# A change to a kernel

A Trainium2 kernel in Tile. Each change is traced through the code before it is run; then its result is given, and at the end why.

## The inputs

From the reference program:

~~~python
D_MODEL = 1024
BATCH = 1
SEQ = 128
DEPTH = 2
DEC_BATCH = 1
DEC_SEQ = 512
PAST_LEN = 128
GRID_W = 64
N_AB = (DEPTH + 1) // 2
N_C = DEPTH // 2
MLA_HEADS = 8
QK_NOPE_DIM = 64
QK_ROPE_DIM = 32
V_HEAD_DIM = 64
Q_LORA_RANK = 384
KV_LORA_RANK = 256
ROPE_BASE = 10000.0
ROPE_AXIS_DIM = QK_ROPE_DIM // 2
Q_BLOCK = 128
ATTN_SCALE = (QK_NOPE_DIM + QK_ROPE_DIM) ** -0.5
GMLP_GROUPS = 8
GMLP_CHUNK = 128
GMLP_WIDTH = D_MODEL // 2
GMLP_GROUP_DIM = GMLP_WIDTH // GMLP_GROUPS
QA_END = Q_LORA_RANK
KVA_END = QA_END + KV_LORA_RANK
KPE_END = KVA_END + QK_ROPE_DIM
IN_AB = KPE_END + 2 * GMLP_WIDTH
MIX_AB = MLA_HEADS * V_HEAD_DIM + GMLP_WIDTH
POOL_WINDOWS = (2, 4, 8, 16)
POOL_GROUP_DIM = D_MODEL // len(POOL_WINDOWS)
D_FF = 4 * D_MODEL
N_MOD = 6
EPS = 1e-6
kernel_name = 'hybrid_mla_gmlp_pool_diffusion_step'
_first_inputs = setup_inputs
_narrow_inputs = setup_inputs
~~~

The reference program's inputs, by name, type and shape:

~~~text
x_prompt: float32 [1, 128, 1024]
x_sample: float32 [1, 512, 1024]
cache_ckv: float32 [1, 1, 128, 256]
cache_kpe: float32 [1, 1, 128, 32]
c: float32 [1, 1024]
c_ctx: float32 [1024]
w_mod: float32 [2, 1024, 6144]
b_mod: float32 [2, 6144]
norm1_g: float32 [2, 1024]
norm2_g: float32 [2, 1024]
w_in_ab: float32 [1, 1024, 1696]
q_a_g: float32 [1, 384]
kv_a_g: float32 [1, 256]
w_q_b: float32 [1, 384, 768]
w_kv_b: float32 [1, 256, 1024]
gmlp_v_g: float32 [1, 512]
w_spatial: float32 [1, 8, 128, 128]
b_spatial: float32 [1, 8, 128]
w_out_ab: float32 [1, 1024, 1024]
w_pool: float32 [1, 4, 256, 256]
pool_scale: float32 [1, 1024]
w_ff1: float32 [2, 1024, 4096]
w_ff2: float32 [2, 4096, 1024]
final_g: float32 [1024]
~~~

## The kernel

This version passes the check below. Parts that the changes do not touch are left out, as marked.

~~~python
from contextlib import ExitStack
import numpy as np
import concourse.bass as bass
import concourse.tile as tile
from concourse import mybir
from concourse._compat import with_exitstack
from concourse.masks import make_identity
F32 = mybir.dt.float32
F32R = mybir.dt.float32r
AF = mybir.ActivationFunctionType
ALU = mybir.AluOpType
AX = mybir.AxisListType
PSUM = bass.MemoryType.PSUM
DRAM = bass.MemoryType.DRAM
D = 1024
KD = D // 128
NS, NP = 512, 128
T = NS + NP
NT = T // 128
NH = 8
NOPE, ROPE, VD = 64, 32, 64
RQ, RKV = 384, 256
GW = 512
FF = 4096
FB = 4
NFB = FF // (128 * FB)
PAST = 128
NKEY = PAST + T
EPS = 1e-6
SCALE = float((NOPE + ROPE) ** -0.5)
# ... lines 31 to 40 stand in the diff
KV_LAG = 1
KV_AT = {0: 0, 2: 3, 5: 6}
def segs(c):
    out = []
    if c[0] < NS:
        out.append((c[0], min(c[1], NS), 0))
    if c[1] > NS:
        out.append((max(c[0], NS), c[1], 1))
    return out
def run_gen(g):
    for _ in g:
        pass
class Background:
    def __init__(self):
        self.q = []
    def add(self, g):
        self.q.append(g)
    def step(self, n=1):
        while n > 0 and self.q:
            try:
                if next(self.q[0]) == "stop":
                    return
                n -= 1
            except StopIteration:
                self.q.pop(0)
    def drain(self):
        while self.q:
            self.step(1 << 30)
class Weights:
    def __init__(self, nc, raw):
        self.nc, self.raw = nc, raw
        self.items, self.loaded, self.done = [], 0, 0
        self.raw_live, self.raw_cap, self.tiles, self.live, self.cap = 0, RAWB, {}, 0, 0
        self.raws = {}
        self.slots = None
        self.caps = {}
        self.lo = nc.vector
        self.own = {}
# ... lines 79 to 81 left out
    def add(self, key, loads, size, use=None):
        self.items.append((key, loads, size, use))
    def loads(self):
        while self.loaded < len(self.items):
            key, loads, size, use = self.items[self.loaded]
            self.raw_cap = self.caps.get(key, self.raw_cap)
            if self.raw_live + len(loads) > self.raw_cap:
                return
            ts = []
            for src, shape in loads:
                t = self.raw.tile([128, 1024], F32, tag="raw", name="raw")
                n = int(np.prod(shape))
                v = t[:, 0:n]
                if len(shape) == 2:
                    v = v.rearrange("p (k n) -> p k n", k=shape[0])
                self.nc.sync.dma_start(out=v, in_=src)
                ts.append(t)
            self.raw_live += len(loads)
            self.raws[self.loaded] = ts
            self.loaded += 1
    def pump(self, n=1):
        if self.skip:
            self.skip = False
            return
        while n > 0 and self.done < len(self.items):
            key, loads, size, use = self.items[self.done]
            own = self.own.get(key)
            if use is None and own is None and self.live >= self.cap or key == self.hold:
                return
            self.loads()
            if self.done not in self.raws:
                return
            ts = self.raws.pop(self.done)
            if use is None:
                if own is None:
                    w = self.slots.tile([128, 2, 1024], F32R, tag="w", name="w")
                    self.live += 1
                else:
                    w = own()
                r = ts[0][:, 0:size]
                self.nc.scalar.activation(out=w[:, 0, 0:size], in_=r, func=AF.Copy)
                lo = self.nc.gpsimd if key[0] in self.slow else self.lo
                lo.tensor_tensor(
                    out=w[:, 1, 0:size], in0=r, in1=w[:, 0, 0:size].bitcast(F32), op=ALU.subtract
                )
                self.tiles[key] = w
                rest = None
            else:
                rest = use(ts)
            self.done += 1
            for f in self.later:
                f[0] -= 1
            self.flush(0)
            if rest:
                self.skip = False
                d = self.done
                self.pump()
                rest()
                self.skip = self.done > d
            self.used(len(loads))
            n -= 1
    def used(self, n):
        self.raw_live -= n
        self.loads()
    def flush(self, n=1 << 30):
        due = [f for f in self.later if f[0] <= n]
        self.later = [f for f in self.later if f[0] > n]
        for f in due:
            f[1]()
    def need(self, key):
        while key not in self.tiles:
            self.skip = False
            d = self.done
            self.pump(1)
            assert self.done > d, (key, self.items[self.done][0], self.live)
        return self.tiles[key]
    def free(self, key):
        del self.tiles[key]
        self.live -= key not in self.own
@with_exitstack
def body(ctx, tc, a):
    nc = tc.nc
    mm = nc.tensor.matmul
    act = nc.scalar.activation
    vec = nc.vector
    enter = ctx.enter_context
    enter(tc.manual_schedule())
    def pool(name, bufs, side=None, space=None):
# ... lines 170 to 172 left out
        if space is not None:
            kw["space"] = space
        s = ExitStack()
        p = s.enter_context(tc.tile_pool(name=name, bufs=bufs, **kw))
# ... lines 177 to 180 left out
    rawp, s_raw = pool("rawp", RAWB)
    sc, s_sc = pool("sc", 5)
    dr, s_dr = pool("dr", 1, space=DRAM)
    psa, s_psa = pool("psa", 1, space=PSUM)
    st = Weights(nc, rawp)
    bg = Background()
    def hl(hi, lo, src):
        act(out=hi, in_=src, func=AF.Copy)
        vec.tensor_tensor(out=lo, in0=src, in1=hi.bitcast(F32), op=ALU.subtract)
# ... lines 190 to 196 left out
    ones = const.tile([128, 1], F32, name="ones")
# ... lines 198 to 211 left out
    vec.tensor_scalar(out=sl, in0=sl, scalar1=1.0, scalar2=None, op0=ALU.add)
# ... lines 213 to 215 left out
    vec.tensor_tensor(out=cs[:, :, 0:2], in0=cvec, in1=sl, op=ALU.mult)
    modc = {}
# ... lines 218 to 235 left out
    def mod_end(l, g):
        ps = mod_ps.pop((l, g))
        row = sc.tile([128, 512], F32, tag="modrow", name="modrow", bufs=1)
# ... lines 239 to 254 left out
        modc[l, j] = m
# ... lines 256 to 273 left out
    mod0_row = sc.tile([128, 512], F32, tag="modrow", name="mod0_row", bufs=1)
# ... lines 275 to 281 left out
        ps = mod0_ps[:, half]
# ... lines 283 to 294 left out
    def mod0_cols(f, p):
        row = rows0.pop(f)
# ... lines 297 to 316 left out
    def vmod_use(l, j, k):
        def use(ts):
            if k == 0:
                mod_ps[l, j] = [rawp.tile([128, 1024], F32, tag="raw", name=f"acc{c}") for c in range(2)]
            acc, raw = mod_ps[l, j], ts[0]
# ... lines 322 to 334 left out
    def vmod_sum(l, j):
        acc = mod_ps.pop((l, j))
        ps = psa.tile([128, 512], F32, tag="mod", name="mod_ps")
# ... lines 338 to 342 left out
        row = sc.tile([128, 512], F32, tag="modrow", name="modrow", bufs=1)
        vec.tensor_copy(row, ps)
        mod_ps[l, j] = row
    def vmod_end(l, j):
        row = mod_ps.pop((l, j))
        pt = psa.tile([128, 4, 4, 32], F32, tag="mod", name="vmod_pt")
        for i in range(4):
            nc.tensor.transpose(pt[:, i, :, :].rearrange("p q n -> p (q n)"), row[:, tok(i)], ident)
        m = const.tile([128, 8, 2], F32, name=f"mod{l}{j}")
        for h in range(2):
            b = V["b_mod", l][:, 8 * j + 4 * h:8 * j + 4 * h + 4]
            vec.tensor_tensor(
                out=m[:, 4 * h:4 * h + 4, :], in0=pt[:, :, 2 * h:2 * h + 2, 0],
                in1=b.unsqueeze(2).to_broadcast([128, 4, 2]), op=ALU.add,
            )
        mod_done(l, j, m)
    def vmods(l):
        for j in range(6):
            for k in range(KD):
                w = a["w_mod"][l, k * 128:(k + 1) * 128, j * 1024:(j + 1) * 1024]
                yield ("mod", l, j, k), [(w, (1024,))], 0, vmod_use(l, j, k)
            yield None
    def tok(t):
        return slice(t * 128, (t + 1) * 128)
# ... lines 367 to 388 left out
    st.hold = ("mod", 0, 1, 0)
# ... lines 390 to 393 left out
    def add_w1(l, b):
        k = 0
        while k < KD:
            n = 1 if (l, b) == (0, 0) and k < 4 else 2
            W1.add(("w1", l, b, k))
            st.add(("w1", l, b, k), [(rows(a["w_ff1"][l], k, n, b * 512, 512), (n, 512))], n * 512)
            k += n
    def add_w2(l, b):
        for k in range(FB):
            r = (b * FB + k) * 128
            st.add(("w2", l, b, k), [(a["w_ff2"][l, r:r + 128, :], (1024,))], 1024)
    for l in range(2):
        add_w1(l, 0)
        vm = vmods(1)
        for b in range(1, NFB + 1):
# ... lines 409 to 412 left out
            if l == 0:
                ws, st.items[n0:] = st.items[n0:], []
                for i, w in enumerate(ws):
                    st.items.append(w)
                    v = next(vm, None) if VM_AT[0] <= 8 * b + i < VM_AT[1] else None
                    if v:
                        st.items.append(v)
                        st.caps.setdefault(v[0], RAWB - 2)
    def new_x():
        hs = [xp.tile([128, 4, T], F32, tag="X", name=f"x{i}") for i in range(2)]
# ... lines 423 to 430 left out
    tq = right.tile([128, 2, T], F32, name="tq")
    junk = tq.rearrange("p a t -> p (a t)")[:, 0:1024]
    xr = right.tile([128, KD, T], F32, tag="vn", name="xr")
# ... lines 434 to 443 left out
    st.loads()
    def rsqrt_cols(ss, n, dim, nm, scale=1.0):
        y, t, v = (sc.tile([128, 8], F32, tag="m", name=nm + i, bufs=10)[:, 0:n] for i in "ytv")
        vec.tensor_scalar(out=v, in0=ss, scalar1=1.0 / dim, scalar2=EPS, op0=ALU.mult, op1=ALU.add)
        act(out=y, in_=v, func=AF.Sqrt)
        vec.reciprocal(y, y)
        vec.tensor_tensor(out=t, in0=y, in1=v, op=ALU.mult)
        vec.scalar_tensor_tensor(out=t, in0=t, scalar=-0.5, in1=y, op0=ALU.mult, op1=ALU.mult)
        vec.scalar_tensor_tensor(out=y, in0=t, scalar=1.5, in1=y, op0=ALU.add, op1=ALU.mult)
        if scale != 1.0:
            vec.tensor_scalar(out=y, in0=y, scalar1=scale, scalar2=None, op0=ALU.mult)
        return y
    def subtiles(c):
        n = c[1] - c[0]
        out = [(o, 0) for o in range(0, n - 127, 128)]
        if n % 128:
            out.append((n - 128, 128 - n % 128))
        return out
    def spread(R, y, c):
        for j, (o, skip) in enumerate(subtiles(c)):
            mm(
# ... lines 465 to 467 left out
    class Norm:
        n_made = 0
        def __init__(self, x, c, eng=None):
            self.x, self.c, self.n = x, c, c[1] - c[0]
            self.eng = eng or nc.gpsimd
            self.wait, self.pairs = [], None
            Norm.n_made += 1
            self.seen, self.last = 0, []
            self.nm = f"nrm{Norm.n_made}"
            self.psum = lambda: psa.tile([128, 512], F32, tag="a", name="R_ps")
        def new(self, nm):
            return sc.tile([128, 332], F32, tag="n", name=nm)[:, 0:self.n]
        def square(self, k):
            if self.pairs is None:
                q = self.new("sq")
            else:
                if self.seen % 2 == 0:
                    self.pairs.append(new_hc("sq").bitcast(F32))
                q = self.pairs[-1][:, self.seen % 2, 0:self.n]
            act(out=q, in_=self.x[k][:, self.c[0]:self.c[1]], func=AF.Square)
            self.add()
# ... lines 489 to 495 stand in the diff
            else:
                self.last.append(q)
        def add(self):
            for q in self.wait:
                self.eng.tensor_tensor(out=self.acc, in0=self.acc, in1=q, op=ALU.add)
            self.wait = []
# ... lines 502 to 512 stand in the diff
            spread(self.R, y, self.c)
            yield
    def new_hc(nm):
        return hp.tile([128, 2, HW], F32R, tag="h", name=nm)
    def new_h(nm):
        return hp.tile([128, T], F32R, tag="h", name=nm)
    def norm_h(N, s, sh, H):
        x, c = N.x, N.c
        yield from N.rest()
        ts = []
        for k in range(KD + 1):
            if k < KD:
                t = N.new("ht")
                ts.append(t)
                H.append(new_hc(f"h{k}"))
                for c0, c1, m in segs(c):
                    v = slice(c0 - c[0], c1 - c[0])
                    vec.scalar_tensor_tensor(
                        out=t[:, v], in0=x[k][:, c0:c1], scalar=s[:, k, m:m + 1], in1=N.R[:, v],
                        op0=ALU.mult, op1=ALU.mult,
                    )
                    act(out=H[k][:, 0, v], in_=t[:, v], func=AF.Identity, bias=sh[:, k, m:m + 1])
            if k:
                for c0, c1, m in segs(c):
                    v = slice(c0 - c[0], c1 - c[0])
                    vec.scalar_tensor_tensor(
                        out=H[k - 1][:, 1, v], in0=ts[k - 1][:, v], scalar=sh[:, k - 1, m:m + 1],
                        in1=H[k - 1][:, 0, v].bitcast(F32), op0=ALU.add, op1=ALU.subtract,
                    )
                yield
    wk, s_wk = pool("wk0", 4, side="right")
    st.slow = SLOW
    st.slots, st.cap = wk, 4
    for k in range(2):
        st.own["wkv", k] = lambda k=k: wkv_t[k]
    C0 = ((0, 332), (332, T))
# ... lines 549 to 551 left out
    vec.tensor_scalar(out=b1, in0=V["b_mod", 0][:, 8:16], scalar1=1.0, scalar2=None, op0=ALU.add)
# ... lines 553 to 556 left out
    spread(misc[:, 0:NP], rx[:, 4:], (NS, T))
    H = [(new_h(f"hh{k}"), new_h(f"hl{k}")) for k in range(KD)]
    s, sh = modc[0, 1, "s"], modc[0, 0]
    def first_h(k):
        for c0, c1, m, R in ((0, NS, 0, Rx), (NS, T, 1, misc[:, 0:NP])):
            hi, lo = (t[:, c0:c1] for t in H[k])
            xv, b = xr[:, k, c0:c1], sh[:, k, m:m + 1]
            vec.scalar_tensor_tensor(
                out=xv, in0=x[k][:, c0:c1], scalar=s[:, k, m:m + 1], in1=R, op0=ALU.mult, op1=ALU.mult
# ... lines 566 to 570 left out
    def low(k, m):
        c0, c1 = (0, NS) if m == 0 else (NS, T)
        vec.scalar_tensor_tensor(
            out=H[k][1][:, c0:c1], in0=xr[:, k, c0:c1], scalar=sh[:, k, m:m + 1],
            in1=H[k][0][:, c0:c1].bitcast(F32), op0=ALU.add, op1=ALU.subtract,
        )
    def mm3(ps, st_, mv, first, last):
        mm(ps, lhsT=st_[0], rhs=mv[0], start=first, stop=False)
        mm(ps, lhsT=st_[0], rhs=mv[1], start=False, stop=False)
        mm(ps, lhsT=st_[1], rhs=mv[0], start=False, stop=last)
    def z_block(nm, items, n, pre=None):
        ps = [psp.tile([128, 512], F32, tag="z", name=f"{nm}_ps") for _ in range(NT)]
        for k0, nk in items:
            w = st.need((nm, k0))
            for k in range(k0, k0 + nk):
# ... lines 586 to 588 left out
                for t in range(NT):
                    mm3(
                        ps[t][:, 0:n],
                        (H[k][0][:, tok(t)], H[k][1][:, tok(t)]),
# ... lines 593 to 596 left out
                    if t == 2:
                        bg.step(2)
            st.free((nm, k0))
            if k0 != items[-1][0]:
                st.pump(2)
# ... lines 602 to 605 left out
    ps_kv = [psp.tile([128, 512], F32, tag="z", name="kv_ps") for _ in range(NT)]
    def kv_step(k):
# ... lines 608 to 611 left out
        for t in range(NT):
            mm3(
                ps_kv[t][:, 0:n],
                (H[k][0][:, tok(t)], H[k][1][:, tok(t)]),
# ... lines 616 to 619 left out
        if k == k0 + kv_k[k0] - 1:
            st.free(("kv", k0))
    st.pump(2)
    for f in range(KD + KV_LAG):
        if f < KD:
            if f < KD - 1:
                while f + 1 not in rows0:
                    st.pump()
# ... lines 628 to 631 left out
        if f + 1 in KV_AT:
            st.pump()
# ... lines 634 to 637 left out
    st.pump(2)
    kvt = right.tile([128, 6, RKV + 128], F32, tag="vn", name="kvt")
    nc.sync.dma_start(out=kvt[:, 0, 0:RKV], in_=a["cache_ckv"])
    xs = dr.tile([128, KD, T], F32, name="xs")
# ... lines 642 to 654 left out
    def kv_post():
        nc.sync.dma_start(out=a["new_kpe"], in_=kpe[:, NT, :])
        rot = sc.tile([128, 332], F32, tag="n", name="rot")[:, 0:256].rearrange("p (a t f) -> p a t f", a=2, t=4)
        vec.tensor_tensor(out=rot[:, 0], in0=kpe[:, 1:5, :], in1=kcs[:, 0], op=ALU.mult)
# ... lines 659 to 663 left out
        vec.tensor_tensor(out=kpe[:, 1:5, :], in0=rot[:, 0], in1=rot[:, 1], op=ALU.add)
# ... lines 665 to 711 left out
    bg.drain()
# ... lines 713 to 752 left out
    bg.drain()
# ... lines 754 to 759 left out
            junk = sc.tile([128, 512], F32, tag="modrow", name="junk5", bufs=1)
# ... lines 761 to 773 left out
    Q, last = [], []
    def late(*now):
        for lo, t, hi in last:
# ... lines 777 to 802 left out
    bg.drain()
# ... lines 804 to 814 left out
        vec.scalar_tensor_tensor(out=u, in0=p, scalar=V["b_s"][:, g:g + 1], in1=u, op0=ALU.add, op1=ALU.mult)
# ... lines 816 to 830 left out
    for hp_ in range(NH // 2):
        for c0 in (0, 384):
# ... lines 833 to 842 left out
            for e in range(2):
                r = slice(64 * e, 64 * e + 64)
                hi, lo = (t[r, 2 * hp_ + e, c0:c0 + 384] for t in kT)
# ... lines 846 to 865 left out
    at, s_at = pool("at", 1, side="right")
# ... lines 867 to 869 left out
    PTp = rawp.tile([128, 2, 128], F32, tag="raw", name="PTp")
    O, G = {}, {}
    cell = {}
# ... lines 873 to 879 left out
        ps = ps_s.tile([128, 2, 512], F32, tag="s", name="s_ps")
# ... lines 881 to 898 left out
        cell[i] = ps
# ... lines 900 to 903 left out
        ps = cell[i]
# ... lines 905 to 911 left out
        cell[i] = (v, m)
# ... lines 913 to 929 left out
        cell[i] = (P, m)
# ... lines 931 to 955 left out
    def transposes(i):
        kind, h, t = steps[i]
        todo = []
        if kind == "s":
            P = cell.pop(i)[0]
            part = PT[h % 2].rearrange("p t j n -> p (t j n)")
            for j in range(5):
# ... lines 963 to 966 left out
                if b % 4 == 3:
                    v = slice((b - 3) * 128, (b + 1) * 128)
                    todo.append((part[:, v], cell["pt"]))
            return todo
        pt = t_bank()
        if kind == "p":
            P = cell.pop(i)[0]
            for e in range(2):
                nc.tensor.transpose(pt[:, tok(e)], P[:, tok(e)], ident)
            todo.append((PTp, pt[:, 0:256].rearrange("p (j n) -> p j n", j=2)))
        else:
            G[h] = [new_hc(f"g{h}{ci}") for ci in range(2)]
# ... lines 979 to 983 left out
            for src, c0, c1 in ((pt, 0, 384), (p2, 384, T)):
                for ci, c in enumerate(C0):
                    a0, a1 = max(c0, c[0]), min(c1, c[1])
                    if a0 < a1:
                        hi, lo = (G[h][ci][:, i_, a0 - c[0]:a1 - c[0]] for i_ in range(2))
                        late.append((hi, lo, src[:, a0 - c0:a1 - c0]))
            cell["late"] = late
        return todo
    events = {}
    def pair(ps, n, j, p_, first, last):
        for e in range(2):
            rhs = PT[e][:, :, j, :] if n == NS else PTp[:, e, :]
            mm(
                ps[64 * e:64 * e + 64, 0:n], lhsT=vv[:, j, 2 * p_ + e, :], rhs=rhs,
                start=first, stop=last, tile_position=(0, 64 * e),
            )
    def heads_out(p_, ps, t0, n):
        o = out_tiles(p_)
        los = []
        for ci, c in enumerate(C0):
            a0, a1 = max(t0, c[0]), min(t0 + n, c[1])
            if a0 < a1:
                src = ps[:, a0 - t0:a1 - t0]
                hi, lo = (o[ci][:, j, a0 - c[0]:a1 - c[0]] for j in range(2))
                act(out=hi, in_=src, func=AF.Copy)
                los.append((hi, lo, src))
        return lows_of(los)
    def values(i, now):
        kind, h, t = steps[i]
        if kind == "s" and h % 2 and t == 3:
            ps = psa.tile([128, 512], F32, tag="a", name="o_ps")
            cell["o"] = ps
            for j in range(SPLIT):
                pair(ps, NS, j, h // 2, j == 0, False)
        elif kind == "p":
            ps = cell.pop("o")
            for j in range(SPLIT, 5):
                pair(ps, NS, j, h, False, j == 4)
            events.setdefault(now, []).append(lambda: heads_out(h, ps, 0, NS))
        elif kind == "g":
            ps = psa.tile([128, 512], F32, tag="mod" if h == NH // 2 - 1 else "a", name="op_ps")
            pair(ps, NP, 5, h, True, True)
            events.setdefault(now, []).append(lambda: heads_out(h, ps, NS, NP))
    def lows_of(todo):
        def f():
            for hi, lo, src in todo:
                vec.tensor_tensor(out=lo, in0=src, in1=hi.bitcast(F32), op=ALU.subtract)
        return f
    n_st = len(steps)
    st.raw_cap = RAWB - 1
    st.hold = "wo", 0
    LAG, turn = 3, [0]
    def copy(out, src):
        turn[0] += 1
        (vec.tensor_copy if turn[0] % 2 else nc.scalar.copy)(out, src)
    for i in range(n_st + LAG + 2):
# ... lines 1040 to 1042 left out
        if i % 3 != 2:
            st.pump()
# ... lines 1045 to 1052 left out
        for hi, lo, src in cell.pop("late", ()):
            act(out=hi, in_=src, func=AF.Copy)
            vec.tensor_tensor(out=lo, in0=src, in1=hi.bitcast(F32), op=ALU.subtract)
        for f in events.pop(i, ()) if i < n_st + LAG else ():
            f()()
        for n, (out, src) in enumerate(todo):
            copy(out, src)
# ... lines 1060 to 1069 left out
    st.slots, st.cap, st.hold, st.raw_cap = fw, 8, None, RAWB
    for k in range(4):
        st.own["w1", 0, 0, k] = lambda: fa.tile([128, 2, 512], F32R, tag="aa", name="w1h")
    for i in sorted(events):
        st.pump(2)
# ... lines 1075 to 1079 left out
    def residual(ps, d, c, gate, col=None):
        for c0, c1, m in segs(c):
            xv = x[d][:, c0:c1]
            p0 = col(c0) if col else c0 - c[0]
            vec.scalar_tensor_tensor(
                out=xv, in0=ps[:, p0:p0 + c1 - c0], scalar=gate[:, d, m:m + 1], in1=xv, op0=ALU.mult, op1=ALU.add
            )
    def bank(nm, n):
        return psm.tile([128, 512], F32, tag="m", name=nm)[:, 0:n]
    OG = [O[k] if k < 4 else G[k - 4] for k in range(8)]
    H = [[], []]
    for ci, c in enumerate(C0):
        n = c[1] - c[0]
        N = Norm(x, c)
        for d0, nd in ((0, 6), (6, 2)) if ci == 0 else ((d, 1) for d in range(KD)):
            pss = [bank("wo_ps", n) for _ in range(nd)]
            for j, k in enumerate(wo_k):
                w = st.need(("wo", k))
                for d in range(d0, d0 + nd):
                    mm3(
                        pss[d - d0],
                        (w[:, 0, tok(d)], w[:, 1, tok(d)]),
                        (OG[k][ci][:, 0, 0:n], OG[k][ci][:, 1, 0:n]),
                        j == 0,
                        j == 7,
                    )
                if d0 == KD - 1:
                    st.free(("wo", k))
                if ci and j % 4 == 1:
                    bg.step(3)
            for d in range(d0, d0 + nd):
                residual(pss[d - d0], d, c, modc[0, 2])
                N.square(d)
            if ci and d0 >= 3:
# ... lines 1114 to 1140 stand in the diff
            aa = A[b, f]
            r = fr.tile([128, 2, 352], F32, tag="r", name="r").rearrange("p a n -> p (a n)")
            for ci, ps in pss:
                c = C[ci]
                rv = r[:, c[0]:c[1]]
                act(out=rv, in_=ps, func=AF.Relu)
                vec.tensor_tensor(out=rv, in0=rv, in1=ps, op=ALU.mult)
            lo, hi = C[pss[0][0]][0], C[pss[-1][0]][1]
            act(out=aa[:, 0, lo:hi], in_=r[:, lo:hi], func=AF.Copy)
            vec.tensor_tensor(
                out=aa[:, 1, lo:hi], in0=r[:, lo:hi], in1=aa[:, 0, lo:hi].bitcast(F32), op=ALU.subtract
            )
        def down(b, d, c, ps=None, last=True):
            first = ps is None
            if first:
                ps = bank("dn_ps", c[1] - c[0])
            for k in range(FB):
                w = st.need(("w2", l, b, k))
                mm3(
                    ps,
                    (w[:, 0, tok(d)], w[:, 1, tok(d)]),
                    (A[b, k][:, 0, c[0]:c[1]], A[b, k][:, 1, c[0]:c[1]]),
                    first and k == 0,
                    last and k == FB - 1,
                )
            return ps
        def free1(b):
# ... lines 1168 to 1185 stand in the diff
        f2 = 0
        while f2 < NFB:
            if f1 < NFB and f1 < f2 + 2:
# ... lines 1189 to 1217 stand in the diff
                    st.pump()
                    for c in C:
                        residual(down(f2, d, c), d, c, modc[l, 5])
            else:
                for c in CL:
                    for d in range(KD):
                        st.pump()
                        residual(down(f2, d, c), d, c, modc[l, 5])
                        per_d(c, d)
                    per_c(c)
            for k in range(FB):
                st.free(("w2", l, f2, k))
            f2 += 1
    C1 = ((0, 324), (324, T))
    hg = {}
    PDs = {}
    cnt = const.tile([128, 4, 4, 8], F32, name="cnt")
    nc.gpsimd.dma_start(out=cnt, in_=a["cnt"])
# ... lines 1236 to 1241 stand in the diff
        return c0 - (C0[0][1] - HALO) + (0 if c0 < NS else PAD)
    def pool_h(ci):
        N = norms[C0[ci]]
        c, s, sh = N.c, modc[1, 1, "s"], modc[1, 0]
        yield from N.rest()
        for g in G_ORDER:
            for k in (2 * g, 2 * g + 1):
                t = N.new("pt")
                vec.tensor_tensor(out=t, in0=x[k][:, c[0]:c[1]], in1=N.R, op=ALU.mult)
                for c0, c1, m in segs(c):
                    v = slice(c0 - c[0], c1 - c[0])
                    p0 = pcol(ci, c0)
                    act(
                        out=hg[ci, g][:, k % 2, p0:p0 + c1 - c0], in_=t[:, v], func=AF.Identity,
# ... lines 1256 to 1268 stand in the diff
        j0 = pcol(ci, c[0]) - W // 2
# ... lines 1270 to 1280 stand in the diff
                nxt = own[i % 2][:, :, 0:L]
            else:
                nxt = fr.tile([128, 2, 352], F32, tag="r", name="win")[:, :, 0:L]
            eng.tensor_tensor(out=nxt, in0=cur[:, :, 0:L], in1=cur[:, :, w:w + L], op=ALU.add)
            cur, w, i = nxt, 2 * w, i + 1
            yield
        cell["win", g] = cur
    def pool_diff(ci, g):
        c = C1[ci]
        W = 2 << g
        src = cell.pop(("win", g)) if g else None
# ... lines 1292 to 1298 stand in the diff
            prev = hg[ci, g][:, :, p0 - 1:p0 - 1 + L]
            vec.tensor_tensor(out=dif, in0=prev, in1=hv, op=ALU.subtract)
            for at_ in ends:
                v = pcol(ci, at_) - p0
# ... lines 1303 to 1319 stand in the diff
        for _ in range(5):
            yield next(hgen)
        run_gen(windows(ci, 3, nc.gpsimd))
        yield from hgen
        for g in G_ORDER[1:]:
            if g:
                yield from windows(ci, g, vec)
            yield from pool_diff(ci, g)
        yield from pool_diff(ci, 3)
    def final_tile(t, fg):
        y = rawp.tile([128, D], F32, tag="raw", name="y")
        ss = sc.tile([128, 8], F32, tag="m", name="ssy", bufs=10)
        ps = []
        for q in range(2):
            p = bank("y_ps", 512)
            ps.append(p)
# ... lines 1336 to 1338 left out
        yield
        vec.tensor_tensor(out=ss[:, 2:3], in0=ss[:, 0:1], in1=ss[:, 1:2], op=ALU.add)
        r = rsqrt_cols(ss[:, 2:3], 1, D, f"ry{t}")
        yield
        for q in range(2):
            v = slice(512 * q, 512 * q + 512)
            vec.scalar_tensor_tensor(out=y[:, v], in0=ps[q], scalar=r, in1=fg[:, v], op0=ALU.mult, op1=ALU.mult)
        nc.sync.dma_start(out=a["y"][tok(t), :], in_=y)
        yield
    def final(c):
        if c[0] == 0:
            fg = rawp.tile([128, D], F32, tag="raw", name="fg")
            nc.sync.dma_start(out=fg, in_=a["final_g"].to_broadcast([128, D]))
            cell["fg"] = fg
        for t in range(c[0] // 128, c[1] // 128):
            bg.add(final_tile(t, cell["fg"]))
        if c[1] == T:
            bg.drain()
    def pool_mm(ci, N):
        c = C1[ci]
        p0 = pcol(ci, c[0])
        L = pcol(ci, c[1] - 1) + 1 - p0
        for g in G_ORDER[1:] + G_ORDER[:1]:
            for m in range(2):
                ps = bank("pool_ps", L)
                for k in range(2):
                    mm(
                        ps, lhsT=wp[g][:, k, tok(m)], rhs=PDs[ci, g][:, k, :],
                        start=(k == 0), stop=(k == 1),
# ... lines 1368 to 1373 stand in the diff
        src = a["w_pool"].rearrange("g (k p) n -> p g k n", p=128)
        for g in G_ORDER[1:] + G_ORDER[:1]:
# ... lines 1376 to 1384 stand in the diff
            if c == C0[1]:
                norms[c].pairs = []
# ... lines 1387 to 1396 stand in the diff
            for g in G_ORDER:
                hg[0, g] = new_hc(f"hg{g}").bitcast(F32)
# ... lines 1399 to 1439 stand in the diff
    return np.ascontiguousarray(v.reshape(-1, 128).T)
def _tables():
    f = np.float32
    t = np.arange(NS)
    inv = (f(10000.0) ** (-np.arange(0, 16, 2, dtype=f) / f(16))).astype(f)
    ang = np.stack([(t // 64).astype(f)[:, None] * inv, (t % 64).astype(f)[:, None] * inv], axis=1)
    cos, sin = np.cos(ang).astype(f), np.sin(ang).astype(f)
    c = np.stack([cos, cos], axis=2).reshape(NS, ROPE)
    s = np.stack([-sin, sin], axis=2).reshape(NS, ROPE)
    kcs = np.stack([c, s]).reshape(2, NS // 128, 128, ROPE).transpose(2, 0, 1, 3)
    tq = np.ones((128, 2, T), f)
    for par, (pe, sw) in enumerate(((64, 96), (0, 32))):
        tq[pe:pe + 32, par, 0:NS] = c.T
        tq[sw:sw + 32, par, 0:NS] = s.T
        tq[sw:sw + 32, par, NS:T] = 0.0
    cnt = np.zeros((4, 4, 8), f)
    for g, w in enumerate((2, 4, 8, 16)):
# ... lines 1457 to 1464 stand in the diff
    import concourse.bacc as _bacc
    from concourse.bass_utils import run_bass_kernel_spmd as _run
    i = {k: np.asarray(v) for k, v in inputs.items()}
    kcs, tq, cnt = _tables()
    w_q = i["w_q_b"][0].reshape(RQ, NH, NOPE + ROPE)
    nope, pe = w_q[..., :NOPE], w_q[..., NOPE:]
    sw = pe.reshape(RQ, NH, 2, 2, 8)[:, :, :, ::-1].reshape(RQ, NH, ROPE)
    even = np.concatenate([nope, pe, sw], axis=-1)
    odd = np.concatenate([pe, sw, nope], axis=-1)
    w_qx = np.stack([even[:, 0::2], odd[:, 1::2]], axis=2).reshape(RQ, NH * 128)
    w_kv = i["w_kv_b"][0].reshape(RKV, NH, 2, 64).transpose(0, 2, 1, 3).reshape(RKV, 1024)
    vecs = []
    for l in range(2):
        vecs += [_cols(i["b_mod"][l]), _cols(i["norm1_g"][l]), _cols(i["norm2_g"][l])]
    vecs += [_cols(i["pool_scale"][0]), _cols(i["q_a_g"][0]), i["b_spatial"][0].T]
    arrays = {
# ... lines 1481 to 1500 left out
        "cnt": cnt,
    }
    outs = {"y": (T, D), "new_ckv": (NP, RKV), "new_kpe": (NP, ROPE)}
# ... lines 1504 to 1520 left out
~~~

## The check

Each version is built for the chip and then run in the instruction-level simulator with its race detector on. The run must end, and the outputs must be finite and agree with the reference within bounds. A version can fail by a data race, a semaphore race, a deadlock, NaN or inf, wrong values, a read of memory that it has not written, or a refusal by the build. The simulator fills memory that was never written with NaN and refuses most reads of bytes that still belong to an earlier tile. Tile gives a tile its slot at its first write; tiles of one tag take their slots in the order in which the code first writes them, while other ready work may be reordered; a deadlock over slots is found when the kernel is built. The race detector takes semaphore waits and drains, with what follows from them, as order. Queue order serves between TensorE's matmuls and transposes, except in the row-tile case below; on another engine it does not order a compute instruction's write after an earlier compute instruction's read, whatever the distance. It also counts as data races, when nothing orders them, two engines on one PSUM bank and 32-partition quadrant, reads included; two matmuls from different row tiles of one tiling mode into one bank and quadrant; and two Pool instructions in which different Q7 cores both read or both write the same 16 partitions, the cores being counted from each operand's start partition. A wait on an engine's compute instruction covers its earlier compute instructions. Most reads of SBUF or PSUM bytes last written under another tensor's name are refused, padding included.

## Change 1, to the kernel above

~~~diff
--- before.py
+++ after.py
@@ -31,10 +31,14 @@
 PAD = 8
 HW = 340
 RAWB = 5
-POOL_AT = 5
+POOL_AT = 6
 MID_AT = 5
+WIDE = (1, 2), (4, 4)
+NLAST = 2
+STEPS = (4,) * 8
+TURNS = '11w', '', '1w', '0w11', '0w11', '0110', '011', '011', '01', '1', '1', '1', '1', '111', '111', '', ''
 VM_LAG = 3, 4
-AHEAD = 4
+AHEAD = (4, 4), (1, 1, 1, 1, 1, 1, 2)
 SPLIT = 3
 SLOW = "ws", "wkv"
 VM_AT = 11, 64
@@ -489,7 +493,7 @@
             self.seen += 1
             if self.seen == 1:
                 self.acc = q
-            elif self.seen < KD - 1:
+            elif self.seen <= KD - NLAST:
                 self.wait.append(q)
                 if self.eng is nc.gpsimd:
                     self.add()
@@ -502,11 +506,12 @@
         def rest(self):
             sub = subtiles(self.c)
             yield "stop"
+            self.add()
             ps = self.psum()
             cols = ps[:, 400:400 + len(sub)]
             for j, (o, _) in enumerate(sub):
                 for i, q in enumerate([self.acc] + self.last):
-                    mm(cols[:, j:j + 1], lhsT=q[:, o:o + 128], rhs=ones, start=(i == 0), stop=(i == 2))
+                    mm(cols[:, j:j + 1], lhsT=q[:, o:o + 128], rhs=ones, start=(i == 0), stop=(i == len(self.last)))
             y = rsqrt_cols(cols, len(sub), D, self.nm)
             self.R = ps[:, 0:self.n]
             yield "stop"
@@ -1114,27 +1119,25 @@
                 st.pump()
         bg.add(norm_h(N, modc[0, 4, "s"], modc[0, 3], H[ci]))
         bg.step()
-    def mlp(l, C, H, lead, CL, per_d, per_c, mid, tick=None):
+    def mlp(l, C, H, lead, CL, per_d, per_c, mid, tick=None, turn=None):
         A = {}
-        def up(b, f, ci, tick=None):
+        def up(b, fs, ci, tick=None):
             n = C[ci][1] - C[ci][0]
-            ps = bank("up_ps", n)
+            pss = [bank("up_ps", n) for _ in fs]
             for k in range(KD):
-                if k == 4 and tick:
-                    tick()
-                key = ("w1", l, b, k)
-                o = f * 128
+                if tick:
+                    tick(k)
+                key, o = ("w1", l, b, k), 0
                 if key not in W1:
-                    key, o = ("w1", l, b, k - 1), o + 512
+                    key, o = ("w1", l, b, k - 1), 512
                 w = st.need(key)
-                mm3(
-                    ps,
-                    (w[:, 0, o:o + 128], w[:, 1, o:o + 128]),
-                    (H[ci][k][:, 0, 0:n], H[ci][k][:, 1, 0:n]),
-                    k == 0,
-                    k == KD - 1,
-                )
-            return ps
+                for f, ps in zip(fs, pss):
+                    v = slice(o + f * 128, o + f * 128 + 128)
+                    mm3(
+                        ps, (w[:, 0, v], w[:, 1, v]), (H[ci][k][:, 0, 0:n], H[ci][k][:, 1, 0:n]),
+                        k == 0, k == KD - 1,
+                    )
+            return pss
         def square_relu(b, f, pss):
             if (b, f) not in A:
                 A[b, f] = fa.tile([128, 2, T], F32R, tag="aa", name="aa")
@@ -1168,18 +1171,32 @@
             for k in range(KD):
                 if ("w1", l, b, k) in W1:
                     st.free(("w1", l, b, k))
+        def lead_tick(ci, k):
+            if turn and ci == 0:
+                turn(TURNS[k + 1])
+            else:
+                bg.step(STEPS[k])
         while not H[0]:
             bg.step()
         for ci in range(2):
-            for i in range(lead):
-                ps = up(i // FB, i % FB, ci, lambda: bg.step(3))
-                bg.step(4)
-                square_relu(i // FB, i % FB, [(ci, ps)])
-                if mid and not ci:
-                    mid(i)
-                if ci and i % FB == FB - 1:
-                    free1(i // FB)
-                st.pump()
+            i = 0
+            while i < lead:
+                n = WIDE[l][ci] if i == 0 else 1
+                b, fs = i // FB, [(i + j) % FB for j in range(n)]
+                pss = up(b, fs, ci, (lambda k: lead_tick(ci, k)) if n > 1 else lambda k: bg.step(3 * (k == 4 and not (turn and ci == 0))))
+                if ci and (i + n) % FB == 0:
+                    free1(b)
+                for j in range(n):
+                    if turn and ci == 0:
+                        turn(TURNS[9 + i + j])
+                    else:
+                        bg.step(4)
+                    square_relu(b, fs[j], [(ci, pss[j])])
+                    if mid and not ci:
+                        mid(i + j)
+                    if not (turn and n > 1 and ci == 0):
+                        st.pump()
+                i += n
             if ci == 0:
                 bg.drain()
         f1 = lead // FB
@@ -1189,29 +1206,32 @@
                 for f in range(FB):
                     pss = []
                     for ci in range(2):
-                        pss.append((ci, up(f1, f, ci)))
+                        pss.append((ci, up(f1, [f], ci)[0]))
                         st.pump()
                     square_relu(f1, f, pss)
                 free1(f1)
                 f1 += 1
                 continue
             if tick and f2 == NFB - 2:
-                for c in C:
-                    n = AHEAD if c is C[0] else 1
-                    for d0 in range(0, KD, n):
+                for c, sizes in zip(C, AHEAD):
+                    d0 = 0
+                    for n in sizes:
                         pss = []
                         for d in range(d0, d0 + n):
                             pss.append(down(f2, d, c, None, False))
-                            if n > 1:
+                            if c is C[0]:
                                 st.pump()
-                        tick(c)
+                        if c is C[1] and d0 + n == KD:
+                            for k in range(FB):
+                                st.free(("w2", l, f2, k))
+                        tick(c, d0)
                         for d in range(d0, d0 + n):
                             residual(down(f2 + 1, d, c, pss[d - d0]), d, c, modc[l, 5])
                             per_d(c, d)
+                        d0 += n
                     per_c(c)
-                for b in (f2, f2 + 1):
-                    for k in range(FB):
-                        st.free(("w2", l, b, k))
+                for k in range(FB):
+                    st.free(("w2", l, f2 + 1, k))
                 return
             if f2 < NFB - 1:
                 for d in range(KD):
@@ -1236,6 +1256,10 @@
     norms = {}
     G_ORDER = (3, 2, 1, 0)
     HALO = 16
+    H1 = [[], []]
+    def later_h(i):
+        yield from norm_h(N[i], modc[1, 4, "s"], modc[1, 3], H1[i])
+    g0 = later_h(0)
     def pcol(ci, c0):
         if ci == 0:
             return c0 + PAD
@@ -1256,13 +1280,18 @@
                         scale=s[:, k, m:m + 1], bias=sh[:, k, m:m + 1],
                     )
                 yield
+    def keep():
+        n = C0[0][1]
+        row = sc.tile([128, 512], F32, tag="modrow", name="halo", bufs=1)
+        cell["halo"] = row[:, 0:8 * HALO].rearrange("p (g k n) -> p g k n", g=4, k=2)
+        for g in G_ORDER:
+            nc.gpsimd.tensor_copy(cell["halo"][:, g], hg[0, g][:, :, pcol(0, n - HALO):pcol(0, n)])
     def next_h():
-        n = C0[0][1]
         for g in G_ORDER:
             hg[1, g] = fa.tile([128, 2, 352], F32, tag="aa", name=f"hh{g}")
             for z0 in (pcol(1, NS - 1) + 1, pcol(1, T - 1) + 1):
                 nc.gpsimd.memset(hg[1, g][:, :, z0:z0 + PAD], 0.0)
-            nc.gpsimd.tensor_copy(hg[1, g][:, :, 0:HALO], hg[0, g][:, :, pcol(0, n - HALO):pcol(0, n)])
+            nc.gpsimd.tensor_copy(hg[1, g][:, :, 0:HALO], cell["halo"][:, g])
     def windows(ci, g, eng):
         c = C1[ci]
         W = 2 << g
@@ -1270,11 +1299,9 @@
         L = pcol(ci, c[1] - 1) + W // 2 - j0
         cur, w, i = hg[ci, g][:, :, j0:j0 + L], 1, 0
         if eng is nc.gpsimd:
-            if ci:
-                own = [rawp.tile([128, 1024], F32, tag="raw", name=f"win{j}") for j in range(2)]
-                own = [t[:, 0:2 * HW].rearrange("p (k n) -> p k n", k=2) for t in own]
-            else:
-                own = [new_hc(f"win{j}").bitcast(F32) for j in range(2)]
+            own = [new_hc(f"dif{j}").bitcast(F32) for j in (0, 3)]
+            for j, t in zip((0, 3), own):
+                cell["dif", j] = t
         while w < W:
             L -= w
             if eng is nc.gpsimd:
@@ -1292,7 +1319,10 @@
         p0 = pcol(ci, c[0])
         L = pcol(ci, c[1] - 1) + 1 - p0
         hv = hg[ci, g][:, :, p0:p0 + L]
-        dif = new_hc(f"dif{g}").bitcast(F32)[:, :, 0:L]
+        dif = cell.pop(("dif", g), None)
+        if dif is None:
+            dif = new_hc(f"dif{g}").bitcast(F32)
+        dif = dif[:, :, 0:L]
         PDs[ci, g] = dif
         ends = [at_ for at_ in (0, NS) if c[0] <= at_ < c[1]]
         if g == 0:
@@ -1303,17 +1333,18 @@
                 nc.gpsimd.memset(dif[:, :, v:v + 1], 0.0)
             yield
             return
-        vec.scalar_tensor_tensor(out=dif, in0=src, scalar=1.0 / W, in1=hv, op0=ALU.mult, op1=ALU.subtract)
         for e, n, at_ in ((0, 1, 0), (1, 2, NS - PAD), (3, 1, T - PAD)):
             if c[0] <= at_ < c[1]:
                 v0 = pcol(ci, at_) - p0
-                d_, s_, h_ = (
-                    t[:, :, v0:v0 + 2 * PAD * n].rearrange("p k (e m) -> p k e m", e=n)[:, :, :, 0:PAD]
-                    for t in (dif, src, hv)
-                ) if n > 1 else (t[:, :, v0:v0 + PAD].unsqueeze(2) for t in (dif, src, hv))
+                if n > 1:
+                    v = src[:, :, v0:v0 + 2 * PAD * n].rearrange("p k (e m) -> p k e m", e=n)[:, :, :, 0:PAD]
+                else:
+                    v = src[:, :, v0:v0 + PAD].unsqueeze(2)
                 cb = cnt[:, g, e:e + n, :].unsqueeze(1).to_broadcast([128, 2, n, PAD])
-                vec.tensor_tensor(out=d_, in0=s_, in1=cb, op=ALU.mult)
-                vec.tensor_tensor(out=d_, in0=d_, in1=h_, op=ALU.subtract)
+                vec.tensor_tensor(out=v, in0=v, in1=cb, op=ALU.mult)
+        vec.scalar_tensor_tensor(
+            out=dif, in0=src[:, :, 0:L], scalar=1.0 / W, in1=hv, op0=ALU.mult, op1=ALU.subtract
+        )
         yield
     def pool_vec(ci):
         hgen = pool_h(ci)
@@ -1368,6 +1399,8 @@
                     )
                 residual(ps, 2 * g + m, c, modc[1, 2, "p"], lambda c0: pcol(ci, c0) - p0)
                 N.square(2 * g + m)
+                if ci == 0 and m:
+                    st.pump()
     N = {}
     wp = {}
     def load_wp():
@@ -1376,9 +1409,21 @@
             wp[g] = new_hc(f"wp{g}").bitcast(F32).rearrange("p a n -> p (a n)")[:, 0:512]
             wp[g] = wp[g].rearrange("p (k n) -> p k n", k=2)
             nc.sync.dma_start(out=wp[g], in_=src[:, g])
-    def tick0(c):
-        if c == C0[1]:
+    def tick0(c, d):
+        if c == C0[0]:
+            return
+        if d != POOL_AT:
             bg.step(3)
+            return
+        bg.drain()
+        st.flush()
+        keep()
+        st.lo = nc.gpsimd
+        st.caps["w1", 1, 0, 0] = RAWB
+        N[0] = Norm(x, C1[0], vec)
+        pool_mm(0, N[0])
+        bg.add(g0)
+        bg.step()
     def per_d0(c, d):
         if d == 0:
             norms[c] = Norm(x, c)
@@ -1387,10 +1432,8 @@
         norms[c].square(d)
         if c == C0[1]:
             bg.step(3)
-            if d == POOL_AT:
-                bg.drain()
-                N[0] = Norm(x, C1[0], vec)
-                pool_mm(0, N[0])
+            if d >= POOL_AT:
+                st.pump()
     def per_c0(c):
         if c == C0[0]:
             load_wp()
@@ -1399,41 +1442,27 @@
                 nc.gpsimd.memset(hg[0, g][:, :, 0:PAD], 0.0)
             bg.add(pool_vec(0))
     mlp(0, C0, H, FB, C0, per_d0, per_c0, None, tick0)
-    H = [[], []]
+    H = H1
     N[1] = Norm(x, C1[1], vec)
     norms[C0[1]].psum = lambda: bank("R_ps", 512)
-    g0, g1 = norm_h(N[0], modc[1, 4, "s"], modc[1, 3], H[0]), pool_vec(1)
-    def go(g, n=1):
-        for _ in range(n):
-            next(g)
-    st.flush()
+    next_h()
+    g1 = pool_vec(1)
     st.raw_cap = RAWB
-    st.caps["w1", 1, 1, 2] = RAWB - 2
-    go(g0, 2)
-    next_h()
-    st.pump(2)
-    go(g0, 3)
-    go(g1, 2)
-    go(g0)
-    st.pump(2)
-    go(g0)
-    go(g1)
-    st.lo = nc.gpsimd
-    for _ in range(4):
-        go(g0)
-        st.pump()
-    st.lo = vec
-    run_gen(g0)
-    bg.add(g1)
+    def turn1(what):
+        for t in what:
+            if t in "01":
+                next((g0, g1)[int(t)], None)
+            else:
+                st.lo = nc.gpsimd if t == "w" else vec
+                st.pump()
+                st.lo = vec
+    turn1(TURNS[0])
     def mid1(i):
-        if i == 3:
-            bg.drain()
-            st.raw_cap = RAWB
-            st.loads()
         if i == MID_AT:
+            turn1("1" * 30)
             pool_mm(1, N[1])
             bg.add(norm_h(N[1], modc[1, 4, "s"], modc[1, 3], H[1]))
-    mlp(1, C1, H, 2 * FB, ((0, 384), (384, T)), lambda c, d: bg.step(2), lambda c: final(c), mid1)
+    mlp(1, C1, H, 2 * FB, ((0, 384), (384, T)), lambda c, d: bg.step(2), lambda c: final(c), mid1, None, turn1)
     for s_ in (s_psm, s_fw, s_fa, s_fr, s_psa, s_dr, s_sc, s_raw, s_xp, s_hp, s_const):
         s_.close()
 def _cols(v):
@@ -1457,8 +1486,8 @@
         for e, n in ((0, NS), (2, NP)):
             tt = np.arange(n)
             k = np.clip(tt + w // 2, 0, n) - np.clip(tt - w // 2, 0, n)
-            cnt[g, e] = f(1) / k[:8].astype(f)
-            cnt[g, e + 1] = f(1) / k[-8:].astype(f)
+            cnt[g, e] = f(w) * (f(1) / k[:8].astype(f))
+            cnt[g, e + 1] = f(w) * (f(1) / k[-8:].astype(f))
     cnt = np.broadcast_to(cnt, (128, 4, 4, 8))
     return np.ascontiguousarray(kcs), tq, np.ascontiguousarray(cnt)
 def kernel(**inputs):
~~~

### Trace

1. Inventory in diff order.
- Constants: POOL_AT 6, new WIDE, NLAST, STEPS, TURNS; AHEAD becomes two lists.
- `Norm`: threshold `<= KD - NLAST`; `rest` adds `self.add()`; stop flag is `len(self.last)`.
- `mlp`: `up` takes several f and as many "m" banks; `lead_tick`; a while loop over lead; grouped tail with early frees of w2.
- H1, g0, `keep` ("modrow" slot, bufs=1); `next_h` reads the halo.
- `windows` on Pool uses the dif0 and dif3 tiles ("h") in place of raw or win tiles; `pool_diff` scales edges in src first, then subtracts.
- `pool_mm` pumps; `tick0` runs the pool for ci=0; `per_d0` pumps; the tail is driven by `turn1`; `cnt` is multiplied by w.

2. Norm. KD - NLAST = 6, so squares 2..6 go to wait and 7, 8 to last, as `seen < 7` gave. `[self.acc] + self.last` has three entries and stop falls at i=2. The added `self.add()` finds wait empty, since `square` calls `self.add()` at 7 and 8.

3. Tail of layer 0. The sizes (4,4) and (1,1,1,1,1,1,2) each sum to 8. For C[1], d0=6, n=2: `down(6,6)` and `down(6,7)` are issued, then w2 of block 6 is freed. Could a later down still ask for it? Only `down(f2 + 1, ...)` follows, which needs block 7. Live weights fall from 8 to 4, and the four pumps in `pool_mm(0)` can bring w1(1,0), returning to 8. Pumps at d=6 and 7 then meet `self.live >= self.cap` and return, without an assert. The open accumulators hold 2 "m" banks while pool_ps uses others; the wo loop holds six at once, so the pool has at least six.

4. `tick0(c, 6)`. `bg.drain()` ends pool_vec(0), so all hg[0] reads and dif writes are issued before `pool_mm(0)`. That residual touches x columns 0..324 only, and C0[0] ended at 332, so layer 0 is complete there; x[6], x[7] in 332..640 are still being summed, disjoint. `st.flush()` would run any remaining vmod_sum and vmod_end, so modc[1,3] and [1,4] exist. Were all mod items done? VM_AT ends at 64, which precedes block 8's items if each block adds eight, and w2 block 7 was already needed in C[0].

5. `keep`. The row takes the only modrow slot after the flush, so the mod rows have been read. It writes `row[:, 0:128]` for all four g; the source columns pcol(0,316)=324 to 340 lie in hg[0], whose data spans 8..340. `next_h` reads the same 16 columns per k. It runs before any later printed modrow writer.

6. g0 steps. The tick's `bg.step()` reaches the first "stop"; at d=6 the step computes the cols and meets the second; at d=7 three nexts do the spread, then k=0,1, then k=2. So h0..h2 exist and the low halves of h0 and h1 are written.

Layer 1, `up(0,[0..3],0)` calls `tick(k)` before the matmul of k. k=0 ''; k=1 '1w'; both ready. k=2 '0w11': low of h2. k=3: h3. k=4 '0110': h4, h5. k=5: h6. k=6: h7. k=7: exhausted, `next(..., None)`. Each H half is written before its read. g0 also sits in bg, where the later drain pops it.

7. g1 steps. pool_vec(1) yields 5, then 6 more from hgen, 3+1 for g=2, 2+1 for g=1, 1 for g=0, 1 for g=3: 20. The ones in TURNS: 2, 3, 5, 7, 9, 11, 13, 14 through k=7, then 15, 16, 17, 18 for i=0..3, and 21 at i=4. TURNS[9+i+j] tops out at 16, the last of 17 entries. Does hg[1] in "aa" starve the A tiles? Four hg plus A for i=0..3 make eight, which the two-block lookahead already needs; by i=4 g1 is ended and hg is released. MID_AT=5 comes afterwards.

8. "h" slots. ci=0 peak: wp 4, hg 4, own 2, dif2 and dif1, three pairs: 15. Afterwards wp 4, at most 4 pairs, h0..h2: at most 11. T0's two steps read the pairs still in use in `rest`, freeing them. Own is allocated at g1's sixth next (T4). Peak then: h 8, wp 4, dif 4 = 16. Layer 0's H alone takes 16, so a pool that held it suffices. After `pool_mm(1)`, H1[1] replaces wp and dif.

9. The in-place window. W=16, i=0..3 alternates own[0], own[1], own[0], own[1]; cur ends in own[1], the dif3 tile. `pool_diff(3)` pops the same tile, so out and in0 coincide. L starts 339 and ends 339-15=324, equal to Ld=324, so both start at column 0 with equal runs: elementwise exact overlap, and no partial overlap that a two-port mode could spoil. The first nxt is 338 wide, within 340. dif0 is overwritten by `vec.tensor_tensor` only after the last Pool window was issued, on one tile whose dependences Tile tracks.

10. Edge arithmetic. src·(w/k) then ·1/W minus h gives src/k − h, since w = 2<<g = W. For e=1, n=2, the second segment lies 16 columns on, as the pad of 8 makes it. The old code wrote the whole of dif first and then corrected the edges; the new order reads the scaled src. Values agree to rounding. Multiplying in place in src touches only the tile that no one else reads.

11. Weights and banks in layer 1. Four 'w' pumps bring w1(1,1), live 8; i=0 pumps nothing. ci=1, i+n=4 frees block 0, i=7 frees block 1. Four up banks plus R_ps make five. `st.lo` set to Pool in `tick0` is returned to vec by the first 'w'; its operands are SBUF tiles, legal for Pool. Raw tiles lose the window users, which only relieves that tag.

12. "n" slots (5): N[0]'s acc and two last are freed by its `rest`; then two ht and one pt at most. "a" passes from pool_vec(0)'s R to N[0] and later N[1], while C0[1]'s R goes to a "m" bank. fr's "r" holds a win across a square_relu: cur, then r, then nxt; each r is finished before the next request, so two slots serve.

13. No fault was met. The riskiest new access is the in-place dif3, closed by `own[i % 2]` ending on index 1 with L equal to Ld; next is H's readiness under TURNS, closed by the count in step 6. The sizes of hp, fa and psm are not printed, which leaves a small doubt about slots. The forecast is that the version passes.

Verdict before the run: it passes the check (chance of passing: 86 in 100).

### Result

The version passed the check.

## Why change 1 passed

A near version deadlocked:

~~~text
DeadlockException: Deadlock detected!
Tile win0_8102 (needed by I-8104, InstTensorTensor from kernel.py::1313) is waiting for a slot of tag 'raw' of pool 'rawp' (bufs=5); all of that tag's slots are held by raw_7923, raw_8063, raw_8065, raw_8070, raw_8100.
If the tiles on a line above must be live at the same time, raise bufs= for their tag or give some of them another tag.
  line 1541, in kernel: with tile.TileContext(nc) as tc:
~~~

From that version to this one (the hunks that bear on the fault; 6 others are left out):

~~~diff
--- before.py
+++ after.py
@@ -1300,9 +1300,7 @@
         cur, w, i = hg[ci, g][:, :, j0:j0 + L], 1, 0
         if eng is nc.gpsimd:
-            if ci:
-                own = [rawp.tile([128, 1024], F32, tag="raw", name=f"win{j}") for j in range(2)]
-                own = [t[:, 0:2 * HW].rearrange("p (k n) -> p k n", k=2) for t in own]
-            else:
-                own = [new_hc(f"win{j}").bitcast(F32) for j in range(2)]
+            own = [new_hc(f"dif{j}").bitcast(F32) for j in (0, 3)]
+            for j, t in zip((0, 3), own):
+                cell["dif", j] = t
         while w < W:
             L -= w
@@ -1322,5 +1320,8 @@
         L = pcol(ci, c[1] - 1) + 1 - p0
         hv = hg[ci, g][:, :, p0:p0 + L]
-        dif = new_hc(f"dif{g}").bitcast(F32)[:, :, 0:L]
+        dif = cell.pop(("dif", g), None)
+        if dif is None:
+            dif = new_hc(f"dif{g}").bitcast(F32)
+        dif = dif[:, :, 0:L]
         PDs[ci, g] = dif
         ends = [at_ for at_ in (0, NS) if c[0] <= at_ < c[1]]
@@ -1447,5 +1449,4 @@
     g1 = pool_vec(1)
     st.raw_cap = RAWB
-    st.caps["w1", 1, 1, 2] = RAWB - 2
     def turn1(what):
         for t in what:
~~~

The place most easily broken is the slot supply for the Pool windows of the second column half. In the near version the lines `if ci:` / `own = [rawp.tile([128, 1024], F32, tag="raw", name=f"win{j}") for j in range(2)]` made the windows compete with weight loads for `RAWB = 5` slots. The message shows `win0_8102` waiting while five `raw` tiles hold them all. The guard there, `st.caps["w1", 1, 1, 2] = RAWB - 2`, lowers the cap only when loading reaches that key, and loading had already passed it. Likely the pumps that would release the five `raw` tiles stand after the window in the code.

Here `own = [new_hc(f"dif{j}").bitcast(F32) for j in (0, 3)]` takes both buffers from tag "h", and `cell.pop(("dif", g), None)` reuses them as the difference tiles, so no extra slot is needed: 8 H tiles, 4 `wp` and 4 differences make 16, what layer 0's 8 `hh`/`hl` pairs take. The reuse is sound because four windows end in `own[1]`, 339 - 15 = 324 wide, the width of `dif`.

The deciding rule, from the message and the code: every tile of a tag needs a slot, and loads may hold all five.

The trace in hindsight. Step 8 decided it, with step 11's "Raw tiles lose the window users, which only relieves that tag"; that is the near version's failing place, though its five slots were not counted. The counts hold on recounting: 20 yields of `pool_vec`, 14 ones through k=7, 339 - 15 = 324, 16 "h" tiles. Steps 3, 7, 8 and 12 lean on sizes of psm, fa, hp and fr that are not printed, and step 4 on left-out lines ("if each block adds eight"). The pass settles those slot doubts for the build and simulator; no run on a chip is shown.

To carry over. When scratch tiles share a tag with a prefetcher whose cap equals the tag's slots, count the loads already live at the scratch's first write, because a cap lowered at a later key does not take them back; when scratch moves to another tag, recount that tag's peak.
